# A change to a kernel

A Trainium2 kernel in raw Bass. Each change is traced through the code before it is run; then its result is given, and at the end why.

## The inputs

From the reference program:

~~~python
D_MODEL = 1024
BATCH = 1
SEQ = 256
DEPTH = 2
N_MEM = 256
EPS = 1e-6
NEG = -1e30
NSA_HEAD_DIM = 64
NSA_HEADS = (D_MODEL // 2) // NSA_HEAD_DIM
NSA_KV_GROUPS = 2
NSA_Q_WIDTH = NSA_HEADS * NSA_HEAD_DIM
NSA_KV_WIDTH = NSA_KV_GROUPS * NSA_HEAD_DIM
L_CMP = 32
D_CMP = 16
CMP_HIDDEN = 2 * NSA_HEAD_DIM
L_SLC = 64
N_SLC_SEL = 16
WINDOW = 512
Q_BLOCK = 128
FORCE_BONUS = 1.0e3
SGU_WIDTH = D_MODEL // 4
SGU_GROUPS = 4
SGU_CHUNK = 128
POOL_WIDTH = D_MODEL // 4
POOL_WINDOWS = (2, 4, 8, 16)
N_BRANCH = 3
IN_SPLITS = (NSA_Q_WIDTH, 6 * NSA_KV_WIDTH, 3 * NSA_HEADS, 2 * SGU_WIDTH, POOL_WIDTH, N_BRANCH * D_MODEL)
IN_WIDTH = NSA_Q_WIDTH + 6 * NSA_KV_WIDTH + 3 * NSA_HEADS + 2 * SGU_WIDTH + POOL_WIDTH + N_BRANCH * D_MODEL
XA_HEADS = 4
XA_HEAD_DIM = 128
XA_WIDTH = XA_HEADS * XA_HEAD_DIM
PEER_HEADS = 8
PEER_KEYS = 128
PEER_EXPERTS = PEER_KEYS * PEER_KEYS
PEER_QDIM = 128
PEER_TOPK = 16
PEER_BLOCK = 128
kernel_name = "hybrid_nsa_sgu_pool_peer_block"
~~~

The reference program's inputs, by name, type and shape:

~~~text
x: float32 [1, 256, 1024]
mem: float32 [1, 256, 1024]
mix_norm: float32 [2, 1024]
w_in: float32 [2, 1024, 5144]
nsa_q_norm: float32 [2, 64]
nsa_k_norm: float32 [2, 3, 64]
cmp_pe: float32 [2, 2, 32, 64]
cmp_w1: float32 [2, 2, 32, 64, 128]
cmp_w2: float32 [2, 2, 128, 64]
sgu_ln_g: float32 [2, 256]
sgu_ln_b: float32 [2, 256]
sgu_w: float32 [2, 4, 128, 128]
sgu_b: float32 [2, 4, 128]
pool_w: float32 [2, 4, 64, 64]
pool_scale: float32 [2, 256]
lift_a: float32 [2, 512, 1024]
lift_b: float32 [2, 256, 1024]
lift_c: float32 [2, 256, 1024]
w_out: float32 [2, 1024, 1024]
xa_norm: float32 [2, 1024]
mem_norm: float32 [2, 1024]
xa_wq: float32 [2, 1024, 512]
xa_wk: float32 [2, 1024, 512]
xa_wv: float32 [2, 1024, 512]
xa_q_norm: float32 [2, 128]
xa_k_norm: float32 [2, 128]
xa_wo: float32 [2, 512, 1024]
ffn_norm: float32 [2, 1024]
peer_wq: float32 [2, 1024, 1024]
peer_keys1: float32 [2, 128, 64]
peer_keys2: float32 [2, 128, 64]
peer_u: float32 [2, 16384, 1024]
peer_v: float32 [2, 16384, 1024]
~~~

## The kernel

This version passes the check below. Parts that the changes do not touch are left out, as marked.

~~~python
from contextlib import ExitStack
import numpy as np
import concourse.bass as bass
from concourse import mybir
F32 = mybir.dt.float32
F32R = mybir.dt.float32r
BF16 = mybir.dt.bfloat16
U32 = mybir.dt.uint32
ALU = mybir.AluOpType
ACT = mybir.ActivationFunctionType
AX = mybir.AxisListType
P = 128
DEPTH, D, S, MEM = 2, 1024, 256, 256
EPS, NEG = 1e-6, -1e30
HEADS, DK, KVG = 8, 64, 2
PAIRS = HEADS // 2
L_CMP, D_CMP, CMP_HID = 32, 16, 128
N_CMP = (S - L_CMP) // D_CMP + 1
NP_ = 16
SGU_W, SGU_G, POOL_W = 256, 4, 256
# ... lines 21 to 23 left out
T = S // P
KD = D // P
COL = 512
# ... lines 27 to 30 left out
SLOTS = 4
# ... lines 32 to 55 left out
LAST = {b: i + 1 for i, (b, _) in enumerate(ORDER)}
FIRST = {b: i for i, (b, _) in reversed(list(enumerate(ORDER)))}
XQ_DONE = (ORDER.index(("xq", 3)) + 1, LAST["xq"])
SHARED = PROJ + U_PIECES + V_PIECES // 2
PARITY = {b: (i + 1) % 2 for i, b in enumerate(BLOCKS)}
# ... lines 61 to 76 stand in the diff
USES += [("xs0", 0), ("xs1", 1), ("xs2", 2), ("xp_T0", 3), ("xs3", 0), ("xo_T0", 3), ("xp_T1", 1), ("xo_T1", 3), ("xp_T2", 2),
         ("xp_T3", 0), ("xo_T2", 1), ("xo_T3", 3)]
USES += [(f"{r}_T{i}", (i + 2) % 4) for r in ("fu", "ff") for i in range(4)]
USES += [(f"ps0_{i}", i) for i in range(4)] + [(f"ps1_{i}", i) for i in range(4)]
USES += [("slot_T0", 0), ("slot_T1", 1)]
G_TOK = 8
# ... lines 83 to 89 left out
C_QN, C_KN, C_XQN, C_XKN, C_PSC, C_SB, C_END = 32, 33, 36, 37, 38, 40, 44
# ... lines 91 to 102 left out
OFF = {}
_o = 0
for _name, _size in OWN:
    OFF[_name] = _o
    _o += _size
for _name, (_first, _in) in REUSE.items():
    OFF[_name] = OFF[_first] + _in
assert min(OFF["rout"], OFF["rows1"], OFF["topi"]) >= KEYS * S // 2
BIG = KEYS * S
# ... lines 112 to 117 left out
def trunk(nc, x, mem, stream, cols, parb, parr, lnrow, zgw, consts, pm, tril, out):
    ctx = ExitStack()
    with ctx:
        def sb(name, shape, dt=F32):
# ... lines 122 to 128 left out
        h_rows = sb("h_rows", [P, KD, 2, S], F32R)
        h_hi, h_lo = h_rows[:, :, 0, :], h_rows[:, :, 1, :]
        big = sb("big", [P, BIG])
        eg = sb("eg", [P, 2, 2, S], F32R)
        cst = sb("cst", [P, K_END])
        col = sb("col", [P, C_END])
# ... lines 135 to 144 left out
        def region(name, size, *dims):
            v = big[:, OFF[name]:OFF[name] + size]
            if not dims:
                return v
            names = "abcde"[:len(dims)]
            return v.rearrange(f"p ({' '.join(names)}) -> p {' '.join(names)}", **dict(zip(names[1:], dims[1:])))
        memx, xn, junk = (region(n, T * D, T, D) for n in ("memx", "xn", "junk"))
        mk, mv, zq, sg, ot, tmp = (region(n, T * 512, T, 512) for n in ("mk", "mv", "zq", "sg", "o", "tmp"))
# ... lines 153 to 156 left out
        ng = region("ng", T * 24, T, 24)
        rawd = region("rawd", T * 512, T, 4, 2, DK)
        knd = region("knd", T * 512, T, 2, KVG, 2, DK)
        blk = region("blk", 1024, 2, 16, 2, 16)
# ... lines 161 to 170 stand in the diff
        vblk = region("vblk", 512)
        ob, vn = (region(n, T * SGU_W, T, SGU_W) for n in ("ob", "vn"))
        dT = region("dT", 512, 2, S)
# ... lines 174 to 184 left out
        cm = big[:, OFF["cmp"]:OFF["cmp"] + 1024]
        hidT = cm[:, 0:64].rearrange("p (c g n) -> p c g n", c=2, g=2)
        hid_rep = cm[:, 64:192].rearrange("p (g r n) -> p g r n", g=2, r=4)
# ... lines 188 to 194 stand in the diff
        pcT = cm[:, 768:1024].rearrange("p (t s) -> p t s", t=2)
        h2_hi = eg[:, :, :, :].rearrange("p a b s -> p (a b) s")
        rout = region("rout", 2048)
# ... lines 198 to 203 left out
        cmask = cst[:, K_CM:K_CM + 256]
        cneg = cst[:, K_CN:K_CN + 32].rearrange("p (t n) -> p t n", t=2)
# ... lines 206 to 229 left out
        ssh = st[:, 4:28]
        coef = st[:, 28:36]
        nmx = st[:, 36:40].rearrange("p (r h) -> p r h", r=2)
# ... lines 233 to 237 left out
        cmx = st[:, 58:74]
        xr, xtmp, xval = st[:, 4:12], st[:, 12:16], st[:, 16:20]
        xmx = st[:, 58:66].rearrange("p (u h) -> p u h", u=4)
        sums = st[:, 74:90].rearrange("p (r h) -> p r h", r=2)
        acc = ctx.enter_context(nc.psum_tensor("acc", [P, 4, COL], F32))
# ... lines 243 to 256 left out
        used = sem("used")
        PER = dict(
            layer_free=2, half_free=1,
# ... lines 260 to 272 stand in the diff
            u_sum=KEYS - HALF, u_out=KEYS, hot_a_made=2 * G_STEPS, hot_b_made=2 * G_STEPS, hot_w_made=2 * G_STEPS, g_full=2 * G_STEPS, g_out=2 * G_STEPS,
            eg_hi=KEYS, eg_ready=KEYS,
            acc_free0=sum(v == 0 for v in PARITY.values()), acc_free1=sum(v == 1 for v in PARITY.values()))
# ... lines 276 to 294 left out
        def bank(name):
            return aux[:, turn[name][0], :]
        class Engine:
# ... lines 298 to 301 left out
            def wait(self, name, k=None):
                s = sig[name]
                self.e.wait_ge(s.sem, self.value(s, s.per if k is None else k))
            def wait_filled(self, use):
                b, j = turn[use]
                self.e.wait_ge(filled[b].sem, self.value(filled[b], j + 1))
            def wait_drained(self, use):
                b, j = turn[use]
                self.e.wait_ge(drained[b].sem, self.value(drained[b], j + 1))
            def wait_bank_free(self, use):
                b, j = turn[use]
                self.e.wait_ge(drained[b].sem, self.value(drained[b], j))
# ... lines 314 to 321 left out
            def step(self, ins, name=None, drains=None, block=None):
                if drains is not None:
                    b, j = turn[drains]
                    ins.then_inc(drained[b].sem, 1)
                    drained[b].sent += 1
                    self.wait_drained(drains)
                elif block is not None:
                    s = sig[f"acc_free{PARITY[block]}"]
                    ins.then_inc(s.sem, 1)
                    s.sent += 1
                    self.wait_block(block)
                elif name is not None:
                    s = sig[name]
                    ins.then_inc(s.sem, 1)
                    s.sent += 1
                    self.e.wait_ge(s.sem, self.value(s, s.sent))
                else:
                    self.n += 1
                    ins.then_inc(self.own, 1)
                    self.e.wait_ge(self.own, self.n)
# ... lines 342 to 375 left out
        def _(pool):
            pool.sem_inc(lo_ready, HELD)
            for layer in range(DEPTH):
                for first, end in ((0, SHARED), (SHARED, PIECES)):
                    with pool.Fori(0, (end - first) // HELD) as i:
                        for k in range(HELD):
                            if first == SHARED and k == HELD - 1:
                                pool.wait_ge(lo_shared, layer * ((PIECES - SHARED) // HELD) + i + 1)
                                pool.wait_ge(lo_ready, layer * PIECES + i * HELD + (HELD + first + k))
# ... lines 385 to 391 left out
        def _(act):
            def load_memory(a, at):
                act.dma_start(memx, mem.rearrange("(t p) d -> p t d", p=P)).then_inc(sig["mem_in"].sem, 16)
                act.dma_start(col[:], cols[at].rearrange("o p c -> p (o c)")).then_inc(sig["mem_in"].sem, 16)
# ... lines 396 to 406 left out
            act.dma_start(col[:], cols[0:1].rearrange("o p c -> p (o c)")).then_inc(mem_first, 16)
            for at in (COL, COL + 256):
                act.dma_start(memx[:, :, at:at + 256], mem_rows[:, :, at:at + 256]).then_inc(sig["mem_in"].sem, 16)
            act.dma_start(cst[:, K_ID + P:K_END], consts[:, K_ID + P:K_END]).then_inc(const_in, 16)
            def hi_piece(k, turn_value, free_value):
                act.wait_ge(chunk_in[(k // PER_CHUNK) % RAW], turn_value)
                act.wait_ge(used, free_value)
                nc.scalar.activation(w_hi[:, k % SLOTS, :], raw[:, (k // PER_CHUNK) % RAW, k % PER_CHUNK, :],
                                     ACT.Copy).then_inc(hi_ready, 1)
            hi_piece(0, 16, 1)
            first.wait_filled("mem_T0")
# ... lines 418 to 428 left out
            for layer in range(DEPTH):
                marks = counts()
                a = Engine(act, layer, act_step)
                done = [SLOTS + (layer == 0)]
# ... lines 433 to 451 left out
                def hi_T(name, k0, nk, gain=1.0):
                    a.wait_filled(name)
                    src = bank(name).rearrange("p (k t) -> p k t", t=S)
# ... lines 455 to 458 left out
                def half_squares(n):
                    for t in range(T):
                        a.step(nc.scalar.activation(junk[:, t, 0:COL], X[:, t, n * COL:(n + 1) * COL], ACT.Square,
                                                    accum_out=xsq[:, 2 * n + t:2 * n + t + 1]),
# ... lines 463 to 476 left out
                for name, size, src in (("zgw", 256, zgw), ("w1", 4256, parb), ("sgw", 896, parr)):
                    act.dma_start(big[:, OFF[name]:OFF[name] + size],
                                  src[bass.ds(layer, 1)].rearrange("o p c -> p (o c)")).then_inc(params, 16)
                    if layer or name != "zgw":
                        hi(1)
                act.dma_start(lnr, lnrow[bass.ds(layer, 1)].broadcast_to((P, 512))).then_inc(params, 16)
                hi(1)
                act.dma_start(region("tril", 256), tril).then_inc(params, 16)
                hi(1)
                act.dma_start(big[:, OFF["pm"]:OFF["pm"] + 1536], pm).then_inc(params, 16)
# ... lines 487 to 501 left out
                for t in range(T):
                    a.step(nc.scalar.activation(sg[:, t, :], acc[:, PARITY["z_sgu"] * 2 + t, :], ACT.Gelu_apprx_tanh),
# ... lines 504 to 509 stand in the diff
                a.wait_filled("hid_p")
                a.step(nc.scalar.activation(hid_parts, bank("hid_p")[:, 0:CMP_HID], ACT.Copy), drains="hid_p")
                a.wait_filled("hid")
                a.step(nc.scalar.activation(hidT[:, :, :, 0:N_CMP], bank("hid")[:, 0:64].rearrange(
                    "p (c g n) -> p c g n", c=2, g=2)[:, :, :, 0:N_CMP], ACT.Gelu_apprx_tanh), drains="hid")
                a.wait_filled("zg")
                a.step(nc.scalar.activation(ng, bank("zg")[:, 0:48].rearrange("p (t c) -> p t c", t=T), ACT.Tanh,
                                            scale=0.5),
                       drains="zg")
                hi(4)
                a.wait("kc_mean")
# ... lines 521 to 534 stand in the diff
                        a.wait("cs_ready")
                        a.step(nc.scalar.activation(sc, sc, ACT.Exp), "cs_exp")
                    if u == len(UNITS) - 1:
# ... lines 538 to 568 left out
                def x_exps(u):
                    a.wait("xs_ready", u + 1)
                    for t in range(T):
                        rows = bank(f"xs{u}")[:, t * MEM:(t + 1) * MEM]
                        a.step(nc.scalar.activation(rows, rows, ACT.Exp, scale=xr[:, 2 * u + t:2 * u + t + 1], bias=xmx[:, u, t:t + 1],
                                                    accum_out=sums[:, 0, 2 * u + t:2 * u + t + 1]),
                               "xp_exp" if t else None)
                def x_probs(u):
                    use = f"xp_T{u}"
                    a.wait_filled(use)
                    a.step(nc.scalar.activation(xpT[:, u], bank(use).rearrange("p (n s) -> p n s", n=4), ACT.Copy), drains=use)
# ... lines 580 to 633 left out
                def key_hi(i, key):
                    if key >= 2:
                        act.wait_ge(used, layer * PIECES + i * 8 + (SLOTS + PROJ + U_PIECES + 2 * (key - 1)))
                    nc.scalar.activation(eg[:, key % 2, 0, :], key_rows(i, key), ACT.Copy).then_inc(sig["eg_hi"].sem, 1)
# ... lines 638 to 701 left out
        def _(pe_):
# ... lines 703 to 723 left out
            for layer in range(DEPTH):
# ... lines 725 to 728 left out
                def fill(ins, use):
                    b, _ = turn[use]
                    ins.then_inc(filled[b].sem, 1)
                    filled[b].sent += 1
                def transposes(use, sources, waited=False):
                    if not waited:
                        e.wait_bank_free(use)
                    at = 0
                    for src in sources:
                        rows = src.shape[0]
                        ins = pe_.transpose(bank(use)[:, at:at + rows], src, ident[0:rows, 0:rows])
                        at += rows
                    fill(ins, use)
# ... lines 742 to 745 left out
                def rows_there(tag, kt):
                    rows = (tag, kt if tag == "xo" else kt // 2)
                    if rows not in waited:
                        waited.add(rows)
                        if (tag, kt) == ("br", 6):
                            e.wait("yrows_ready")
# ... lines 752 to 755 left out
                def query_piece(at, slot, r_hi, r_lo, first, last):
                    for h in range(4):
                        dst = acc[:, at + h // 2, (h % 2) * S:(h % 2 + 1) * S]
# ... lines 759 to 763 left out
                def x_query_piece(at, slot, k0, first, last):
                    for i in range(2):
                        r_hi, r_lo = h_hi[:, k0 + i, :], h_lo[:, k0 + i, :]
                        for h in range(2):
                            dst = acc[:, at, h * S:(h + 1) * S]
# ... lines 769 to 773 left out
                def take(n):
                    for _ in range(n):
                        b, k = ORDER[done[0]]
                        first, last = done[0] == FIRST[b], done[0] == LAST[b] - 1
                        if first:
                            i = BLOCKS.index(b)
                            s = sig[f"acc_free{PARITY[b]}"]
                            pe_.wait_ge(s.sem, s.value(layer, i // 2))
                        pe_.wait_ge(lo_ready, layer * PIECES + (HELD + done[0] + 1))
                        slot = done[0] % SLOTS
                        tag, row = ROWS.get(b.rstrip("01"), ("mix", 0))
                        kt = row + k if tag != "xa" else 2 * (k % 4)
                        rows_there(tag, kt)
                        r_hi, r_lo = rows_of(tag, kt)
                        if tag == "xa":
                            ins = x_query_piece(PARITY[b] * 2 + k // 4, slot, 2 * (k % 4), k % 4 == 0, k % 4 == 3)
                        elif tag == "fu":
                            ins = query_piece(PARITY[b] * 2, slot, r_hi[:, kt, :], r_lo[:, kt, :], first, last)
                        for t in range(T if tag not in ("fu", "xa") else 0):
                            dst = acc[:, PARITY[b] * 2 + t, :]
                            ts = slice(t * P, (t + 1) * P)
                            pe_.matmul(dst, r_hi[:, kt, ts], w_hi[:, slot, :], start=first, stop=False)
                            pe_.matmul(dst, r_hi[:, kt, ts], w_lo[:, slot, :], start=False, stop=False)
                            ins = pe_.matmul(dst, r_lo[:, kt, ts], w_hi[:, slot, :], start=False, stop=last)
                        ins.then_inc(used, 1)
                        done[0] += 1
# ... lines 800 to 818 left out
                for r in range(KD // 4):
                    for part in range(2):
                        for j in range(4):
                            k = 4 * r + j
                            ins = pe_.matmul(bank("zg_p")[32 * j:32 * j + 32, 0:S], zgr[:, k, :],
                                             rows_of("mix", k)[part][:, k, :].bitcast(F32), start=(r == 0 and part == 0),
                                             stop=(r == KD // 4 - 1 and part == 1))
                fill(ins, "zg_p")
                e.wait("knd_ready")
# ... lines 828 to 837 stand in the diff
                    for j in range(4):
                        c, lp = j // 2, (j % 2) * (L_CMP // 4) + r
                        ins = pe_.matmul(bank("hid_p")[32 * j:32 * j + 32, 0:CMP_HID], blk[:, c, lp, :, :].rearrange("p g n -> p (g n)"),
# ... lines 841 to 853 left out
                e.wait_drained("hid_p")
                e.wait_bank_free("hid")
                fill(pe_.matmul(bank("hid")[:, 0:64], hid_parts, fold, start=True, stop=True), "hid")
                e.wait_drained("zg_p")
                e.wait_bank_free("zg")
                for t in range(T):
# ... lines 860 to 866 stand in the diff
                                start=True, stop=True), "cmp_k")
# ... lines 868 to 874 stand in the diff
                for g in range(SGU_G):
                    cs = slice(g * 64, (g + 1) * 64)
# ... lines 877 to 879 left out
                e.wait_drained("pool_d1")
                e.wait_bank_free("pool_y")
# ... lines 882 to 886 left out
                e.wait_bank_free("kc_T")
                e.settle()
# ... lines 889 to 931 stand in the diff
                        transposes("pc_T", [sc[:, t, :, :] for t in range(T)])
                    if u in (2, 3):
                        e.wait_drained("pc_T")
                        e.wait_drained("cmp_v")
                        e.wait_bank_free(f"oc{u - 2}")
                        fill(pe_.matmul(bank(f"oc{u - 2}"), pcT[:, u - 2, :], vblk, start=True, stop=True), f"oc{u - 2}")
                take(4)
                e.wait("o_ready")
                rows_T(["br_T0", "br_T1"], ot)
                take(9)
                for n in range(2):
                    e.wait("merged_ready", n + 1)
# ... lines 944 to 1002 left out
                def key_in(r, kt):
                    q, wk = r // 2, kt % 4
                    wh = w_hi[:, r % SLOTS, wk * P:(wk + 1) * P]
                    dst = acc[:, q % 4, 0:S]
# ... lines 1007 to 1010 left out
                def key_both(r, kt):
                    q, wk = r // 2, kt % 4
                    bank_of, at = q % 4, slice(wk * P, (wk + 1) * P)
# ... lines 1014 to 1033 left out
                for t in range(T):
                    if t:
                        first_keys(2)
                    for i in range(2):
                        for f in range(2):
                            e.wait_bank_free(f"ps{t}_{2 * i + f}")
# ... lines 1040 to 1110 left out
                def last_pieces():
                    pe_.wait_ge(sig["eg_ready"].sem, layer * KEYS + KEYS)
                    pe_.wait_ge(lo_ready, layer * PIECES + (HELD + PROJ + U_PIECES + 2 * KEYS))
                    for t in range(T):
                        ts = slice(t * P, (t + 1) * P)
                        for dh, slot in ((1, 6 % SLOTS), (0, 7 % SLOTS)):
                            dst = acc[:, 2 * dh + t, :]
# ... lines 1118 to 1127 left out
        def _(dve):
# ... lines 1129 to 1136 left out
            def memory_lo(d, i):
                d.wait("mem_hi", i + 1)
                src = bank(f"mem_T{i}").rearrange("p (k t) -> p k t", t=S)
                for k in range(2):
# ... lines 1141 to 1143 left out
                    if k:
                        d.step(ins, drains=f"mem_T{i}")
                    else:
                        d.step(ins)
            first = Engine(dve, 0, dve_step)
            def memory_stats(t):
                first.wait("mem_in")
# ... lines 1151 to 1166 left out
            for layer in range(DEPTH):
# ... lines 1168 to 1170 left out
                def stt(o, i0, s, i1, op0, op1):
                    return V.scalar_tensor_tensor(out=o, in0=i0, scalar=s, in1=i1, op0=op0, op1=op1)
                def lo_T(name, k0, nk, gain=1.0, src=None):
                    hiT[0] += 1
                    d.wait("hi_T", hiT[0])
                    r_hi, r_lo = rows_of(name[:2], k0)
                    if src is None:
                        src = bank(name).rearrange("p (k t) -> p k t", t=S)
                    for k in range(nk):
                        dst, hi = r_lo[:, k0 + k, :], r_hi[:, k0 + k, :].bitcast(F32)
# ... lines 1181 to 1184 left out
                        elif name in turn:
                            d.step(ins, drains=name)
# ... lines 1187 to 1194 left out
                def read_block(b, dsts, scale=None):
                    d.wait_pieces(LAST[b])
                    n = len(dsts)
                    for i, (t, c0, c1, dst) in enumerate(dsts):
                        src = acc[:, PARITY[b] * 2 + t, c0:c1]
# ... lines 1200 to 1202 left out
                d.wait("x_sq", 1)
                d.step(V.tensor_copy(ssm, msq))
                mean(ssx, D, "x_mean")
# ... lines 1206 to 1219 stand in the diff
                    lo_T(f"mix_T{i}", 2 * i, 2, C_MIX + 2 * i)
                mkh = mk.rearrange("p t (h c) -> p (t h) c", c=XD)
                tmph = tmp.rearrange("p t (h c) -> p (t h) c", c=XD)
# ... lines 1223 to 1236 left out
                for i in range(2):
                    d.wait_filled(f"mk_T{i}")
                    d.step(V.tensor_scalar(mkT[:, 2 * i:2 * i + 2, :], bank(f"mk_T{i}").rearrange("p (h m) -> p h m", h=2),
                                           col[:, C_XKN:C_XKN + 1], col[:, C_XQN:C_XQN + 1], ALU.mult, ALU.mult),
                           drains=f"mk_T{i}")
                for t in range(T):
                    src = zkv[:, t, 0:2, :].rearrange("p c (g d) -> p (c g) d", g=2).unsqueeze(2).broadcast_to((P, 4, 2, DK))
                    d.step(V.tensor_copy(rawd[:, t], src), "rawd_ready" if t else None)
                zqh = zq.rearrange("p t (h c) -> p (t h) c", c=DK)
# ... lines 1246 to 1258 left out
                for c in range(2):
# ... lines 1260 to 1262 left out
                    for lh in range(2):
                        for r in range(2):
                            ps = slice(r * DK, (r + 1) * DK)
# ... lines 1266 to 1269 left out
                            if lh and r:
                                d.step(ins, drains=use)
# ... lines 1272 to 1276 left out
                d.step(V.reciprocal(ssh, ssh))
                for t in range(T):
                    for br in range(2):
# ... lines 1280 to 1286 stand in the diff
                    d.step(V.bn_aggr(mvr[:, t, :], bns[:, t, :]))
                d.step(V.tensor_scalar(mvr[:, :, 1], mvr[:, :, 1], 1.0, EPS, ALU.mult, ALU.add), "ln_mean")
                for br in range(2):
# ... lines 1290 to 1307 stand in the diff
                    d.step(V.tensor_scalar(vn[:, t, :], sg[:, t, SGU_W:2 * SGU_W], mvr[:, t, 0:1], mvr[:, t, 1:2],
                                           ALU.subtract, ALU.mult))
                    d.step(V.tensor_tensor(vn[:, t, :], vn[:, t, :], lnr[:, 0:256], ALU.mult))
                    d.step(V.tensor_tensor(vn[:, t, :], vn[:, t, :], lnr[:, 256:512], ALU.add), "vn_ready" if t else None)
                d.wait_drained("hid")
                d.step(V.tensor_copy(hid_rep[:, :, :, 0:N_CMP],
                                     hidT[:, 1, :, 0:N_CMP].unsqueeze(2).broadcast_to((P, 2, 4, N_CMP))), "hidrep")
                for t in range(T):
                    use = f"pool_d{t}"
# ... lines 1317 to 1322 stand in the diff
                d.step(V.tensor_reduce(ssk[0:32], kcq[0:32], AX.X, ALU.add))
                mean(ssk[0:32], DK, "kc_mean")
                d.wait_filled("cmp_v")
                d.step(V.tensor_tensor(vblk.rearrange("p (h c) -> p h c", h=8),
                                       bank("cmp_v")[:, 0:DK].unsqueeze(1).broadcast_to((P, 8, DK)),
                                       bmask.unsqueeze(2).broadcast_to((P, 8, DK)), ALU.mult), drains="cmp_v")
                d.wait("kc_sqrt")
# ... lines 1330 to 1335 stand in the diff
                        cs = slice(g * 64, (g + 1) * 64)
                        at = t * SGU_W + g * 64
                        ins = stt(ob[:, t, cs], bank("mixed")[:, at:at + 64], col[:, C_SB + g:C_SB + g + 1], sg[:, t, cs],
                                  ALU.add, ALU.mult)
                        if t == T - 1 and g == SGU_G - 1:
                            d.step(ins, drains="mixed")
# ... lines 1342 to 1345 left out
                d.wait_filled("pool_y")
                for m in range(2):
                    ins = V.tensor_scalar(yT[:, m, :], bank("pool_y")[:, m * S:(m + 1) * S],
                                          col[:, C_PSC + m:C_PSC + m + 1], None, ALU.mult)
                    if m:
                        d.step(ins, drains="pool_y")
# ... lines 1352 to 1405 stand in the diff
                        d.step(V.tensor_reduce(cmx, scf, AX.X, ALU.add))
                        d.step(V.tensor_scalar(cmx, cmx, 1e-30, None, ALU.max), "pc_ready")
                    if u == 1:
# ... lines 1409 to 1421 stand in the diff
                    b = f"lift_{'abc'[branch]}{n}"
                    d.wait_pieces(LAST[b])
                    gs = slice(branch * D + n * COL, branch * D + (n + 1) * COL)
                    for t in range(T):
                        dst = merged[:, t, n * COL:(n + 1) * COL] if branch == 1 else tmp[:, t, :]
# ... lines 1427 to 1471 left out
                def x_scale(u):
# ... lines 1473 to 1475 left out
                    for t in range(T):
                        ins = V.tensor_scalar(xring[:, u, t, :], bank(use)[:, t * MEM:(t + 1) * MEM], coef[:, 2 * u + t:2 * u + t + 1],
                                              None, ALU.mult)
                        if t:
                            d.step(ins, drains=use)
                        else:
                            d.step(ins)
                def x_probs(u):
                    use = f"xp_T{u}"
                    d.wait_filled(use)
                    d.step(V.tensor_copy(xpT[:, u], bank(use).rearrange("p (n s) -> p n s", n=4)), drains=use)
# ... lines 1487 to 1772 left out
        parts = [proj(inp["xa_wk"][l], 0), proj(inp["xa_wv"][l], 0)] + [proj(w, 0) for w in z]
# ... lines 1774 to 1822 left out
~~~

## The check

Each version is built for the chip and then run in the instruction-level simulator with its race detector on. The run must end, and the outputs must be finite and agree with the reference within bounds. A version can fail by a data race, a semaphore race, a deadlock, NaN or inf, wrong values, a read of memory that it has not written, or a refusal by the build. The simulator fills memory that was never written with NaN and refuses most reads of bytes that still belong to an earlier tile.

## Change 1, to the kernel above

~~~diff
--- before.py
+++ after.py
@@ -61,16 +61,17 @@
 assert PROJ % HELD == 0
 USES = [(f"mem_T{i}", i) for i in range(4)] + [(f"mix_T{i}", i) for i in range(4)]
 USES += [("mk_T0", 0), ("mk_T1", 1), ("zg_p", 2), ("raw_T0", 0), ("raw_T1", 1), ("kn_T0", 3), ("kn_T1", 0),
-         ("q_T0", 1), ("q_T1", 2), ("hid_p", 3), ("zg", 3), ("hid", 2), ("pool_d0", 0), ("pool_d1", 1), ("cmp_k", 2), ("cmp_v", 3),
-         ("mixed", 0), ("pool_y", 1), ("kc_T", 2), ("cmp_s", 3)]
-UNITS = [(t, br, j) for t in range(T) for br in range(2) for j in range(PAIRS)]
+         ("q_T0", 1), ("hid_p", 2), ("pool_d0", 0), ("pool_d1", 3), ("hid", 2), ("zg", 1), ("q_T1", 0), ("cmp_k", 2), ("cmp_v", 3),
+         ("q_T2", 1), ("q_T3", 0), ("mixed", 1), ("pool_y", 0), ("kc_T", 2), ("cmp_s0", 3), ("cmp_s1", 2)]
+GROUP = 4
+UNITS = [(t, g, q) for g in range(KVG) for t in range(T) for q in range(GROUP)]
 USES += [("s0", 0), ("s1", 1)]
 for _u in range(len(UNITS)):
     USES += [(f"p_T{_u}", 2)]
     if _u + 2 < len(UNITS):
         USES += [(f"s{_u + 2}", _u % 2)]
-    if _u % PAIRS == 0:
-        USES += [(f"o{_u // PAIRS}", 3)]
+    if _u % GROUP == 0:
+        USES += [(f"o{_u // GROUP}", 3)]
     USES += {1: [("pc_T", 2)], 2: [("oc0", 2)], 3: [("oc1", 2)]}.get(_u, [])
 USES += [("br_T2", 0), ("br_T0", 1), ("br_T1", 2)]
 USES += [(f"mg_T{i}", (i + 3) % 4) for i in range(4)] + [(f"xa_T{i}", (i + 3) % 4) for i in range(4)]
@@ -161,10 +162,14 @@
         w1 = region("w1", 4096, 2, 16, 128)
         w2 = region("w2", 128, 2, DK)
         pe = region("pe", 32, 2, 16)
-        kTm = region("kTm", 2 * 4 * S, 2, KVG, 2, S)
-        qT = region("qT", PAIRS * S, PAIRS, S)
+        q_rows = region("kTm", 2 * 4 * S, 8, S)
+        k_late = big[:, OFF["mk"] + 512:OFF["mk"] + 768].rearrange("p (b j) -> p b j", b=2)
+        k_blocks = h_rows[:, 0:KD // 2].rearrange("p k n s -> p k (n s)")
+        k_parts = k_blocks.rearrange("p k (m b j) -> p m b k j", m=2, b=2)
+        q_ring = k_blocks[:, 3, :].rearrange("p (u j) -> p u j", u=4)
         sring = region("sring", 1024, 2, 2, 256)
         pT = region("pT", 1024, 2, 4, 128)
+        zq_twice = [region(n, 1024, 8, 2, DK) for n in ("qT", "KV2")]
         xring = region("xring", 2048, 4, 2, MEM)
         xsquare = region("xsquare", 1024, 2, COL)
         xpT = region("xpT", 2048, 4, 4, P)
@@ -188,7 +193,7 @@
         kcs = cm[:, 192:256]
         kcq = cm[:, 256:320]
         kcd = cm[:, 320:448].rearrange("p (a d) -> p a d", a=2)
-        KcB = cm[:, 448:512].rearrange("p (g h n) -> p g h n", g=2, h=2)
+        kc_rows = cm[:, 448:480].rearrange("p (g n) -> p g n", g=2)
         sc = cm[:, 512:768].rearrange("p (t h n) -> p t h n", t=2, h=8)
         fold = cm[:, 768:832]
         hid_parts = cm[:, 832:960]
@@ -260,13 +265,13 @@
             mem_in=32, params=16 * 6,
             mem_hi=4,
             x_sq=3, x_mean=3, x_sqrt=2, xn_ready=2,
-            hi_T=28, yrows_ready=1,
+            hi_T=28, yrows_ready=1, q_twice=1,
             mk_mean=1, mk_sqrt=1, mk_n=1,
             rawd_ready=1, qk_mean=1, qk_sqrt=1, knd_ready=1, qn_ready=1, blk_ready=1,
             hidrep=1, kc_mean=1, kc_sqrt=1, kcd_ready=1,
             sgw_ready=1, ln_mean=1, ln_sqrt=1, vn_ready=1, ob_ready=1,
             cs_ready=1, cs_exp=1, pc_ready=1,
-            s_ready=len(UNITS), p_exp=len(UNITS), o_ready=1, merged_ready=2,
+            q_made=len(UNITS), k_made=2, s_ready=len(UNITS), p_exp=len(UNITS), o_ready=1, merged_ready=2,
             xq_rows=1, xq_square=2, xq_sums=2,
             xq_sqrt=1, xs_ready=XH, xp_exp=XH,
             cv_ready=1, w_exp=1, w_ready=1,
@@ -504,6 +509,9 @@
                            block="z_sgu" if t == T - 1 else None)
                 a.wait_filled("zg_p")
                 a.step(nc.scalar.activation(zg_parts, bank("zg_p")[:, 0:S], ACT.Copy), drains="zg_p")
+                a.wait("qn_ready")
+                for t in range(T):
+                    a.step(nc.scalar.activation(zq_twice[t][:, :, 1, :], zq_twice[t][:, :, 0, :], ACT.Copy), "q_twice" if t else None)
                 hi(2)
                 root(mvr[:, :, 1], "ln_mean", "ln_sqrt")
                 hi(1)
@@ -521,14 +529,15 @@
                 a.step(nc.scalar.activation(ssk[0:32], ssk[0:32], ACT.Sqrt), "kc_sqrt")
                 hi(1)
                 hi(8, True)
-                for u, (t, br, j) in enumerate(UNITS):
+                for u, (t, g, q) in enumerate(UNITS):
                     w = P * (t + 1)
                     a.wait("s_ready", u + 1)
-                    for h in range(2):
-                        a.step(nc.scalar.activation(sring[:, u % 2, h, 0:w], sring[:, u % 2, h, 0:w], ACT.Exp,
-                                                    bias=nmx[:, u % 2, h:h + 1],
-                                                    accum_out=sums[:, (t * 2 + br) % 2, 2 * j + h:2 * j + h + 1]),
-                               "p_exp" if h == 1 else None)
+                    for br in range(2):
+                        at = GROUP * br + q
+                        a.step(nc.scalar.activation(sring[:, u % 2, br, 0:w], sring[:, u % 2, br, 0:w], ACT.Exp,
+                                                    bias=nmx[:, u % 2, br:br + 1],
+                                                    accum_out=sums[:, (u // GROUP) % 2, at:at + 1]),
+                               "p_exp" if br == 1 else None)
                     if due:
                         read_gates(due.pop())
                     if u == 0:
@@ -828,10 +837,12 @@
                 for br in range(2):
                     transposes(f"kn_T{br}", [knd[:, t, br, g, :, :] for g in range(KVG) for t in range(T)])
                 take(1)
-                e.wait("qn_ready")
-                for i in range(2):
-                    transposes(f"q_T{i}", [zq[:, t, j * P:(j + 1) * P] for j in (2 * i, 2 * i + 1) for t in range(T)])
+                def queries_T(i):
+                    transposes(f"q_T{i}", [zq_twice[t][:, h, :, :].rearrange("p n c -> p (n c)")
+                                           for h in (2 * i, 2 * i + 1) for t in range(T)])
                 take(2)
+                e.wait("q_twice")
+                queries_T(0)
                 e.wait("blk_ready")
                 e.wait_bank_free("hid_p")
                 for r in range(L_CMP // 4):
@@ -860,7 +871,9 @@
                     ins = pe_.matmul(bank("zg")[:, t * 24:(t + 1) * 24], zg_parts[:, t * P:(t + 1) * P], zg_fold,
                                      start=True, stop=True)
                 fill(ins, "zg")
-                take(4)
+                take(2)
+                queries_T(1)
+                take(2)
                 e.wait_drained("hid")
                 e.wait_bank_free("cmp_k")
                 fill(pe_.matmul(bank("cmp_k")[0:32, 0:DK], hidT[:, 0, :, :], w2[:, 0, :],
@@ -868,7 +881,10 @@
                 e.wait("hidrep")
                 e.wait_bank_free("cmp_v")
                 fill(pe_.matmul(bank("cmp_v")[:, 0:DK], hid_rep, w2[:, 1, :], start=True, stop=True), "cmp_v")
-                take(4)
+                queries_T(2)
+                take(2)
+                queries_T(3)
+                take(2)
                 e.wait("sgw_ready")
                 e.wait("vn_ready")
                 e.wait_bank_free("mixed")
@@ -889,43 +905,50 @@
                 transposes("kc_T", [kcd[0:32]], waited=True)
                 take(3)
                 def scores(u):
-                    t, br, j = UNITS[u]
+                    t, g, q = UNITS[u]
                     w = P * (t + 1)
+                    e.wait("q_made", u + 1)
+                    if q == 0 and t == T - 1:
+                        e.wait("k_made", g + 1)
                     e.wait_bank_free(f"s{u}")
-                    fill(pe_.matmul(bank(f"s{u}")[:, 0:2 * w], qT[:, j, t * P:(t + 1) * P], kTm[:, br, j // 2, :, 0:w],
-                                    start=True, stop=True), f"s{u}")
-                e.wait_drained("q_T1")
+                    for n in range(2):
+                        keys_at = k_parts[:, n, :, 1 - g:2 - g + t, :]
+                        ins = pe_.matmul(bank(f"s{u}")[:, 0:2 * w], q_ring[:, u % 4, :], keys_at, start=(n == 0), stop=(n == 1))
+                    fill(ins, f"s{u}")
                 e.wait_drained("kn_T1")
                 scores(0)
                 scores(1)
                 e.wait_drained("kc_T")
-                e.wait_bank_free("cmp_s")
+                e.wait_drained("q_T3")
+                e.wait_bank_free("cmp_s0")
+                e.wait_bank_free("cmp_s1")
                 for t in range(T):
-                    for j in range(PAIRS):
-                        at = t * P + j * 32
-                        ins = pe_.matmul(bank("cmp_s")[:, at:at + 32], qT[:, j, t * P:(t + 1) * P], KcB[:, j // 2, :, :],
-                                         start=True, stop=True)
-                fill(ins, "cmp_s")
-                for u, (t, br, j) in enumerate(UNITS):
+                    for h in range(8):
+                        half = slice((h % 2) * DK, (h % 2 + 1) * DK)
+                        at = t * 64 + (h // 2) * 16
+                        ins = pe_.matmul(bank(f"cmp_s{h % 2}")[:, at:at + 16], q_rows[half, h, t * P:(t + 1) * P],
+                                         kc_rows[half, h // GROUP, :], start=True, stop=True)
+                        if t == T - 1 and h >= 6:
+                            fill(ins, f"cmp_s{h % 2}")
+                for u, (t, g, q) in enumerate(UNITS):
                     if u == len(UNITS) - 1:
                         rows_T(["br_T2"], ob)
                     take(1)
                     e.wait("p_exp", u + 1)
-                    transposes(f"p_T{u}", [sring[:, u % 2, h, c * P:(c + 1) * P] for h in range(2) for c in range(t + 1)])
+                    transposes(f"p_T{u}", [sring[:, u % 2, br, c * P:(c + 1) * P] for br in range(2) for c in range(t + 1)])
                     if u + 2 < len(UNITS):
                         scores(u + 2)
                     take(1)
                     e.wait_drained(f"p_T{u}")
-                    use = f"o{u // PAIRS}"
-                    if j == 0:
+                    use = f"o{u // GROUP}"
+                    if q == 0:
                         e.wait_bank_free(use)
-                    for h in range(2):
+                    for br in range(2):
                         for c in range(t + 1):
-                            at = (2 * j + h) * DK
-                            g = j // 2
-                            ins = pe_.matmul(bank(use)[:, at:at + DK], pT[:, u % 2, h * (t + 1) + c, :],
+                            at = (GROUP * br + q) * DK
+                            ins = pe_.matmul(bank(use)[:, at:at + DK], pT[:, u % 2, br * (t + 1) + c, :],
                                              zkv[:, c, 3 + 2 * br, g * DK:(g + 1) * DK], start=(c == 0), stop=(c == t))
-                    if j == PAIRS - 1:
+                    if q == GROUP - 1:
                         fill(ins, use)
                     if u == 1:
                         e.wait("pc_ready")
@@ -1206,14 +1229,11 @@
                 d.wait("x_sqrt", 1)
                 d.step(V.reciprocal(factors, factors))
                 rows_norm(ssx, X, xn, "xn_ready")
-                for br in range(2):
-                    for h in range(2):
-                        d.step(V.memset(kTm[(1 - h) * DK:(2 - h) * DK, br, :, h, :], 0.0))
                 halves = ident.rearrange("p (c a n) -> p c a n", c=2, a=2)
                 d.step(V.tensor_tensor(fold.rearrange("p (c n) -> p c n", c=2), halves[:, :, 0, :], halves[:, :, 1, :], ALU.add))
                 d.step(V.memset(hid_rep, 0.0))
                 d.step(V.memset(hidT, 0.0))
-                d.step(V.memset(KcB, 0.0))
+                d.step(V.memset(kc_rows, 0.0))
                 d.step(V.memset(blk, 0.0))
                 read_block("mem_k", [(t, 0, COL, mk[:, t, :]) for t in range(T)], ssm)
                 for i in range(2):
@@ -1280,7 +1300,10 @@
                         r = ssh[:, 16 + 4 * br + 2 * t:18 + 4 * br + 2 * t].unsqueeze(2).unsqueeze(3).broadcast_to((P, 2, 2, DK))
                         src = zkv[:, t, 2 + 2 * br, :].rearrange("p (g c) -> p g c", g=2).unsqueeze(2).broadcast_to((P, 2, 2, DK))
                         d.step(V.tensor_tensor(knd[:, t, br], src, r, ALU.mult), "knd_ready" if t and br else None)
-                d.step(V.tensor_tensor(zqh, zqh, ssh[:, 0:16].unsqueeze(2).broadcast_to((P, 16, DK)), ALU.mult), "qn_ready")
+                for t in range(T):
+                    d.step(V.tensor_tensor(zq_twice[t][:, :, 0, :], zq[:, t, :].rearrange("p (h c) -> p h c", c=DK),
+                                           ssh[:, 8 * t:8 * t + 8].unsqueeze(2).broadcast_to((P, 8, DK)), ALU.mult),
+                           "qn_ready" if t else None)
                 d.wait_block("z_sgu")
                 for t in range(T):
                     d.step(V.bn_stats(bns[:, t, :], sg[:, t, SGU_W:2 * SGU_W]))
@@ -1290,18 +1313,24 @@
                     use = f"kn_T{br}"
                     d.wait_filled(use)
                     v = bank(use).rearrange("p (g s) -> p g s", g=2)
-                    for h in range(2):
-                        ps = slice(h * DK, (h + 1) * DK)
-                        ins = V.tensor_scalar(kTm[ps, br, :, h, :], v[ps], col[ps, C_KN + 1 + br:C_KN + 2 + br], None, ALU.mult)
-                        if h:
-                            d.step(ins, drains=use)
-                        else:
-                            d.step(ins)
-                for i in range(2):
+                    gain = col[:, C_KN + 1 + br:C_KN + 2 + br]
+                    for g, c in ((0, slice(0, 2)), (1, slice(0, 1))):
+                        src = v[:, g].rearrange("p (c j) -> p c j", c=2)[:, c, :]
+                        hi, lo = (k_parts[:, n, br, 1 - g:1 - g + c.stop, :] for n in range(2))
+                        d.step(V.tensor_scalar(hi, src, gain, None, ALU.mult))
+                        d.step(stt(lo, src, gain, hi.bitcast(F32), ALU.mult, ALU.subtract))
+                    d.step(V.tensor_scalar(k_late[:, br, :], v[:, 1, P:2 * P], gain, None, ALU.mult), "k_made" if br else None, drains=use)
+                def query_rows(i):
                     use = f"q_T{i}"
                     d.wait_filled(use)
-                    d.step(V.tensor_scalar(qT[:, 2 * i:2 * i + 2, :], bank(use).rearrange("p (j s) -> p j s", j=2),
+                    d.step(V.tensor_scalar(q_rows[:, 2 * i:2 * i + 2, :], bank(use).rearrange("p (h s) -> p h s", h=2),
                                            col[:, C_QN:C_QN + 1], None, ALU.mult), drains=use)
+                def unit_query(u):
+                    t, g, q = UNITS[u]
+                    src, dst, low = q_rows[:, GROUP * g + q, t * P:(t + 1) * P], q_ring[:, u % 4, :], slice(DK, P)
+                    d.step(V.tensor_copy(dst, src))
+                    d.step(V.tensor_tensor(dst[low], src[low], dst[low].bitcast(F32), ALU.subtract), "q_made")
+                query_rows(0)
                 d.wait("ln_sqrt")
                 d.step(V.reciprocal(mvr[:, :, 1], mvr[:, :, 1]))
                 for t in range(T):
@@ -1317,6 +1346,9 @@
                     d.wait_filled(use)
                     d.step(V.tensor_copy(dT[:, :, t * P:(t + 1) * P], bank(use)[:, 0:S].rearrange("p (m s) -> p m s", m=2)),
                            drains=use)
+                query_rows(1)
+                for u in range(4):
+                    unit_query(u)
                 d.wait_filled("cmp_k")
                 d.step(V.tensor_copy(kcs[0:32], bank("cmp_k")[0:32, 0:DK]), drains="cmp_k")
                 d.step(V.tensor_tensor(kcq[0:32], kcs[0:32], kcs[0:32], ALU.mult))
@@ -1330,6 +1362,8 @@
                 d.step(V.reciprocal(ssk[0:32], ssk[0:32]))
                 d.step(V.tensor_scalar(kcd[0:32], kcs[0:32].unsqueeze(1).broadcast_to((32, 2, DK)), ssk[0:32], None, ALU.mult),
                        "kcd_ready")
+                query_rows(2)
+                query_rows(3)
                 d.wait_filled("mixed")
                 for t in range(T):
                     for g in range(SGU_G):
@@ -1352,54 +1386,59 @@
                     else:
                         d.step(ins)
                 d.wait_filled("kc_T")
-                kct = bank("kc_T")[:, 0:32].rearrange("p (g n) -> p g n", g=2)
-                for h in range(2):
-                    ps = slice(h * DK, (h + 1) * DK)
-                    ins = V.tensor_scalar(KcB[ps, :, h, 0:N_CMP], kct[ps, :, 0:N_CMP], col[ps, C_KN:C_KN + 1], None, ALU.mult)
-                    if h:
-                        d.step(ins, drains="kc_T")
-                    else:
-                        d.step(ins)
+                d.step(V.tensor_scalar(kc_rows[:, :, 0:N_CMP], bank("kc_T")[:, 0:32].rearrange("p (g n) -> p g n", g=2)[:, :, 0:N_CMP],
+                                       col[:, C_KN:C_KN + 1], None, ALU.mult), drains="kc_T")
                 def unit_scores(u):
-                    t, br, j = UNITS[u]
-                    w = P * (t + 1)
+                    w = P * (UNITS[u][0] + 1)
                     use = f"s{u}"
-                    mask = (cmask[:, P:2 * P] if t == 0 else cmask).unsqueeze(1).broadcast_to((P, 2, w))
+                    mask = (cmask[:, P:2 * P] if w == P else cmask).unsqueeze(1).broadcast_to((P, 2, w))
                     d.wait_filled(use)
                     d.step(stt(sring[:, u % 2, :, 0:w], bank(use)[:, 0:2 * w].rearrange("p (h s) -> p h s", h=2), DK ** -0.5,
                                mask, ALU.mult, ALU.add), drains=use)
                     d.step(V.tensor_reduce(nmx[:, u % 2, :], sring[:, u % 2, :, 0:w], AX.X, ALU.max, negate=True), "s_ready")
                 unit_scores(0)
-                d.wait_filled("cmp_s")
-                for t in range(T):
-                    ins = stt(sc[:, t], bank("cmp_s")[:, t * P:(t + 1) * P].rearrange("p (h n) -> p h n", h=8), DK ** -0.5,
-                              cneg[:, t, :].unsqueeze(1).broadcast_to((P, 8, 16)), ALU.mult, ALU.add)
-                    if t:
-                        d.step(ins, drains="cmp_s")
-                    else:
-                        d.step(ins)
+                for n in range(2):
+                    d.wait_filled(f"cmp_s{n}")
+                    for t in range(T):
+                        ins = stt(sc[:, t, n:8:2, :], bank(f"cmp_s{n}")[:, t * 64:(t + 1) * 64].rearrange("p (h n) -> p h n", h=4),
+                                  DK ** -0.5, cneg[:, t, :].unsqueeze(1).broadcast_to((P, 4, 16)), ALU.mult, ALU.add)
+                        if t:
+                            d.step(ins, drains=f"cmp_s{n}")
+                        else:
+                            d.step(ins)
                 scf = sc.rearrange("p t h n -> p (t h) n")
                 cmb = cmx.unsqueeze(2).broadcast_to((P, 16, 16))
                 d.step(V.tensor_reduce(cmx, scf, AX.X, ALU.max))
                 d.step(V.tensor_tensor(scf, scf, cmb, ALU.subtract), "cs_ready")
-                def combine(use, t, k, weights, first, done=None):
+                def combine(use, shares, weights, dst):
                     d.step(V.reciprocal(coef, weights))
-                    d.step(stt(coef, ng[:, t, k:24:3], 1.0, coef, ALU.add, ALU.mult))
+                    parts = coef if len(shares.shape) == 2 else coef.rearrange("p (b q) -> p b q", b=2)
+                    d.step(stt(parts, shares, 1.0, parts, ALU.add, ALU.mult))
                     d.wait_filled(use)
-                    dst = (ot if first else tmp)[:, t, :].rearrange("p (h c) -> p h c", h=8)
-                    d.step(V.tensor_tensor(dst, bank(use).rearrange("p (h c) -> p h c", h=8),
+                    d.step(V.tensor_tensor(dst.rearrange("p (h c) -> p h c", h=8), bank(use).rearrange("p (h c) -> p h c", h=8),
                                            coef.unsqueeze(2).broadcast_to((P, 8, DK)), ALU.mult), drains=use)
-                    if not first:
-                        d.step(V.tensor_tensor(ot[:, t, :], ot[:, t, :], tmp[:, t, :], ALU.add), done)
+                def combine_group(n, done):
+                    g, t = n // T, n % T
+                    shares = ng[:, t, 3 * GROUP * g:3 * GROUP * (g + 1)].rearrange("p (q k) -> p k q", k=3)[:, 1:3, :]
+                    combine(f"o{n}", shares, sums[:, n % 2, :], tmp[:, t, :])
+                    dst = ot[:, t, g * GROUP * DK:(g + 1) * GROUP * DK]
+                    for br in range(2):
+                        d.step(V.tensor_tensor(dst, dst, tmp[:, t, br * S:(br + 1) * S], ALU.add), done if br else None)
                 unit_scores(1)
                 d.wait_drained("zg")
-                for u, (t, br, j) in enumerate(UNITS):
+                for u, (t, g, q) in enumerate(UNITS):
                     use = f"p_T{u}"
                     d.wait_filled(use)
                     n = 2 * (t + 1)
                     d.step(V.tensor_copy(pT[:, u % 2, 0:n, :], bank(use)[:, 0:n * P].rearrange("p (n s) -> p n s", n=n)), drains=use)
                     if u + 2 < len(UNITS):
                         unit_scores(u + 2)
+                    if u + 4 < len(UNITS):
+                        unit_query(u + 4)
+                    if u == len(UNITS) // 2:
+                        hi, lo = (k_parts[:, n, :, 1, :] for n in range(2))
+                        d.step(V.tensor_copy(hi, k_late))
+                        d.step(V.tensor_tensor(lo, k_late, hi.bitcast(F32), ALU.subtract), "k_made")
                     if u == 0:
                         d.wait("cs_exp")
                         d.step(V.tensor_tensor(sc, sc, cone.unsqueeze(2).broadcast_to((P, 2, 8, 16)), ALU.mult))
@@ -1409,13 +1448,12 @@
                         d.wait_filled("pc_T")
                         d.step(V.tensor_copy(pcT, bank("pc_T")[:, 0:256].rearrange("p (t s) -> p t s", t=2)), drains="pc_T")
                     if u in (2, 3):
-                        combine(f"oc{u - 2}", u - 2, 0, cmx[:, (u - 2) * 8:(u - 1) * 8], True)
+                        combine(f"oc{u - 2}", ng[:, u - 2, 0:24:3], cmx[:, (u - 2) * 8:(u - 1) * 8], ot[:, u - 2, :])
                     if u == len(UNITS) - 1:
                         lo_T("br_T2", 4, 2)
                         lo_T("yrows_ready", 6, 2, src=yT)
-                    if j == PAIRS - 1:
-                        combine(f"o{u // PAIRS}", t, 1 + br, sums[:, (t * 2 + br) % 2, :], False,
-                                "o_ready" if u == len(UNITS) - 1 else None)
+                    if q == GROUP - 1:
+                        combine_group(u // GROUP, "o_ready" if u == len(UNITS) - 1 else None)
                 d.wait_block("z_m4")
                 d.wait_block("z_m5")
                 def gate(branch, n):
~~~

### Trace

1. The diff, hunk by hunk.
 - USES and UNITS: `q_T0..3`, `hid_p`, `zg`, `pool_d1` and `cmp_s0/1` move among the four aux banks. Units become (t, g, q), 16 of them.
 - Views: `q_rows` over `kTm`, `k_late` in `mk`, `k_parts` and `q_ring` over `h_rows[:, 0:4]`, `zq_twice` over `qT` and `KV2`.
 - `KcB` becomes `kc_rows`.
 - PER: `q_twice=1`, `q_made=16`, `k_made=2`.
 - ACT: copies for `q_twice`, and exps per branch.
 - PE: `queries_T(0..3)`; scores as two accumulating matmuls behind `q_made` and `k_made`; 16 small `cmp_s` matmuls; o-matmuls indexed by branch.
 - DVE: memsets, query normalisation, key splitting, `query_rows`, `unit_query`, the late key copy, `combine_group`.

2. Key layout. `k_blocks` is [128, 4, 512] and `k_parts` is [128, 2, 2, 4, 128] as (hi/lo, branch, block, j). `q_ring` is block index 3 with four slots of 128. Keys for g=0 go to blocks 1 and 2; g=1 chunk 0 goes to block 0. Scores read `1 - g:2 - g + t`. Unit 0 (g=0, t=0) reads 1:2, unit 4 reads 1:3, unit 8 reads 0:1, unit 12 reads 0:2. Block 1 thus serves g=0 chunk 0 until unit 7 and g=1 chunk 1 from unit 12. No key block reaches block 3. Shapes match: branch 2 × (t+1) × 128 equals `2 * w`.

3. Arithmetic of the split. `zq_twice` repeats each head, so transposed rows 0–63 and 64–127 both hold q. `unit_query` copies rounded values into all 128 rows, then puts `src - dst` in rows 64–127. `knd` repeats the key likewise. The matmul with n=0 gives (q_hi+q_lo)·k_hi, and n=1 adds the k_lo term, with `start=(n == 0), stop=(n == 1)`. The group opens once per bank use, as the Trainium skill's PSUM page wants for accumulation. The values are right.

4. `q_ring` reuse. Is slot u % 4 overwritten while PE still reads it? `unit_query(u + 4)` follows `d.wait_filled("p_T{u}")`. PE issues p_T0 after `scores(0)`, and matmuls start and complete in program order by the Trainium skill's TensorE page, so the filled increment shows that scores(0) is over. For u=11, unit 15 takes slot 3, last read by scores(11). Closed.

5. Bank turns. Bank 1 takes q_T0, zg, q_T2, mixed; bank 0 takes kn_T1, pool_d0, q_T1, q_T3, pool_y. The printed PE order agrees: `queries_T(0)`, zg, `queries_T(1)`, `queries_T(2)`, `queries_T(3)`, mixed. DVE drains q_T1 after pool_d1, and q_T2 and q_T3 before mixed. `cmp_s0` uses row half 0–63 in bank 3 and `cmp_s1` half 64–127 in bank 2, so two row tiles never write one bank. The pool_d matmuls are left out, so their exact place is not checked.

6. `q_twice`. DVE writes slot 0 of the pair and raises `qn_ready` at t=1; ACT waits for it, copies, and raises `q_twice` once. PE waits before `queries_T(0)`. The count of 1 agrees with PER.

7. `q_made`. Four calls come before the units and 12 inside them (u=0..11), giving 16. The step `d.step(..., "q_made")` has a name and no `drains`, so each call increments. `scores(u)` waits for u+1: scores(0) needs 1, scores(15) needs 16. Agrees.

8. `k_made`. PER says 2. The waits are `if q == 0 and t == T - 1: e.wait("k_made", g + 1)`: scores(4) asks for the first, scores(12) for the second. The intended increments are two. The late one is `d.step(V.tensor_tensor(lo, k_late, ...), "k_made")` at u == 8. The early one is `d.step(V.tensor_scalar(k_late[:, br, :], ...), "k_made" if br else None, drains=use)`. Does a step with both a name and `drains` raise both?

9. The body of `step` is printed whole. It opens `if drains is not None:`, where `ins.then_inc(drained[b].sem, 1)` and `drained[b].sent += 1` are the only increments. `elif block is not None` and `elif name is not None` are alternatives. With `use = "kn_T1"` and br=1 the first branch is taken and the name is dropped. `drained[0]` rises; `k_made` does not. For br=0 the name is None anyway. So before u == 8 on DVE, `k_made` has received nothing in layer 0.

10. Running it forward in layer 0. `wait` passes k=1 to `value`, whose body is left out. The semaphore has had no increment, and a first-event wait in layer 0 needs one. PE runs scores(0) and scores(1). In its loop u=0 issues p_T0 then scores(2); u=1 issues p_T1 then scores(3). At u=2 it transposes p_T2 and calls scores(4): UNITS[4] is (t=1, g=0, q=0), so it waits on `k_made`.

11. DVE meanwhile. At u=2 it passes `wait_filled("p_T2")`, copies pT, then calls `unit_scores(4)`, which runs `d.wait_filled("s4")`. Bank s4 is filled only after PE's wait. The late `k_made` increment lies at DVE u=8, after this wait in DVE's order. PE waits for DVE u=8; DVE waits at u=2 for PE's s4. Neither can move.

12. Could another line raise `k_made`? Among the printed lines only the two DVE steps name it. A second increment by `drained[0]` does not help, since it is another semaphore. ACT cannot free PE.

13. Other places, briefly. The late key copy at u=8 overwrites block 1 after p_T8 is filled, and scores(7) was issued at PE u=5, so that order holds. `combine_group` reads `sums[:, n % 2, :]`, matching ACT's `(u // GROUP) % 2`. Whether `h_rows[:, 0:4]` is free of projection rows when the keys are written depends on `rows_of`, which is left out. `counts()` is left out as well; a count check there could stop the build, but no printed line shows one.

14. Weighing. The missing first increment is certain on every schedule and stops layer 0 at scores(4), before any output. The aliasing of `h_rows` stays undecided by printed lines. The forecast is a deadlock between PE's wait on `k_made` and DVE's wait for s4.

Verdict before the run: it deadlocks (chance of passing: 3 in 100).

### Result

The version deadlocked.

~~~text
DeadlockException: Deadlock detected!
simulate(): machine quiescent with 16 timeline(s) still parked — deadlock:
  Core 0: PE waits for DVE, DVE waits for PE.
  The program has branches, so an instruction said to be still to come may never run.
  Core 0: PE is stuck at I-4945 (EventSemaphore, just before kernel.py:916): k_made (Sem142) is 0 and must be >= 1. DVE I-11398 (TensorTensor, kernel.py:1441) would add 1, but comes 67 instructions after I-11280, where DVE is stuck; 1 more instruction would add to it.
  Core 0: DVE is stuck at 
~~~

## Trying a fix

Steps 8 to 11 found it: `k_made` (Sem142) at 0 is PE's I-4945; DVE's I-11398, 67 instructions past I-11280, is the late increment. The message is cut at DVE's wait. `wait_drained("kn_T1")` already orders the early keys, so one late event suffices.

~~~diff
--- before.py
+++ after.py
@@ -272,5 +272,5 @@
             sgw_ready=1, ln_mean=1, ln_sqrt=1, vn_ready=1, ob_ready=1,
             cs_ready=1, cs_exp=1, pc_ready=1,
-            q_made=len(UNITS), k_made=2, s_ready=len(UNITS), p_exp=len(UNITS), o_ready=1, merged_ready=2,
+            q_made=len(UNITS), k_made=1, s_ready=len(UNITS), p_exp=len(UNITS), o_ready=1, merged_ready=2,
             xq_rows=1, xq_square=2, xq_sums=2,
             xq_sqrt=1, xs_ready=XH, xp_exp=XH,
@@ -909,6 +909,6 @@
                     w = P * (t + 1)
                     e.wait("q_made", u + 1)
-                    if q == 0 and t == T - 1:
-                        e.wait("k_made", g + 1)
+                    if g == 1 and t == T - 1 and q == 0:
+                        e.wait("k_made")
                     e.wait_bank_free(f"s{u}")
                     for n in range(2):
@@ -1320,5 +1320,5 @@
                         d.step(V.tensor_scalar(hi, src, gain, None, ALU.mult))
                         d.step(stt(lo, src, gain, hi.bitcast(F32), ALU.mult, ALU.subtract))
-                    d.step(V.tensor_scalar(k_late[:, br, :], v[:, 1, P:2 * P], gain, None, ALU.mult), "k_made" if br else None, drains=use)
+                    d.step(V.tensor_scalar(k_late[:, br, :], v[:, 1, P:2 * P], gain, None, ALU.mult), drains=use)
                 def query_rows(i):
                     use = f"q_T{i}"
~~~

`scores(4)` no longer waits for an absent event; `scores(12)`, called at PE u=10, waits for the increment at DVE u=8, which needs only p_T8 and s10, both issued by PE at u=8. The count is now one per layer in PER and in the code. The remaining risk is what the deadlock hid: the reuse of `h_rows`, `mk` and `KV2`, whose other users are partly left out. A pass is likelier than not. Chance of passing: 82 in 100.

The patched version passed the check.

The pass shows that the patched lines end the deadlock and that the check finds no later fault; the patched version was not run on a chip. The patch cures the fault and gives up only the early `k_made` event, which `e.wait_drained("kn_T1")` before `scores(0)` makes needless. `step` still drops a `name` given with `drains`; an assert there would expose a repeat.

## Why change 1 failed

A step sends one signal: `Engine.step` tests `drains`, then `block`, then `name`, and only the first that is given is incremented. A wait for a count of real increments must not lean on one that this chain drops. The rule comes from the code, and the run confirms it.

Before the change the key step passed `drains=use` alone, and `scores` had no wait on `k_made`; `e.wait_drained("kn_T1")` ordered the keys. A chip would hang too (not run): the wait has no reachable increment.

The trace in hindsight. The forecast of a deadlock was right. Step 9 decided it, reading the if/elif chain of `step`; steps 10 and 11 gave the cycle that the message shows. Recounting bears out steps 7 and 13: `q_made` gets 4 + 12 = 16, and the late key copy stands at DVE u=8, after `scores(7)` at PE u=5.

Step 1 lists the bank moves wrongly, without effect on the forecast: `q_T0` keeps bank 1, while `mixed` and `pool_y`, which it omits, exchange banks 0 and 1. Step 10 rested on the left-out body of `value`; the message settles the count that the wait asks for. Step 5 left the place of the pool_d matmuls open, and steps 13 and 14 the rows under `h_rows` and `counts()`. The patched version keeps those bank turns and views, builds and passes, so the check settles these doubts for the simulator only.

To carry over. When a change hands a helper two signals in one call, read the helper's branches to see whether both are sent, then count real increments against each wait and the declared total.
